# A change to a kernel

A Trainium2 kernel in Tile. Each change is traced through the code before it is run; then its result is given, and at the end why.

## The inputs

From the reference program:

~~~python
D_MODEL = 1024
BATCH = 1
SEQ = 512
DEPTH = 1
DEC_BATCH = 1
DEC_SEQ = 64
PAST_LEN = 128
CHUNK = 64
Q_BLOCK = 128
ROPE_THETA = 10000.0
NORM_EPS = 1e-6
NEG_INF = -1e30
MIX_WIDTH = D_MODEL
DIFF_HEADS = 4
DIFF_HEAD_DIM = 64
DIFF_WIDTH = DIFF_HEADS * 2 * DIFF_HEAD_DIM
MLA_HEADS = 4
MLA_Q_LORA = 256
MLA_KV_LORA = 128
MLA_NOPE = 128
MLA_ROPE = 64
MLA_V = 128
MLA_WIDTH = MLA_HEADS * MLA_V
MLA_SCALE = (MLA_NOPE + MLA_ROPE) ** -0.5
OFF_DQ = 0
OFF_DK = OFF_DQ + DIFF_WIDTH
OFF_DV = OFF_DK + DIFF_WIDTH
OFF_CQ = OFF_DV + DIFF_WIDTH
OFF_CKV = OFF_CQ + MLA_Q_LORA
OFF_KR = OFF_CKV + MLA_KV_LORA
IN_COLS = OFF_KR + MLA_ROPE
D_FF = 2816
CONV_W = 3
kernel_name = "hymba_diff_mla_convffn_stream_step"
_drawn_inputs = setup_inputs
def setup_inputs(seed: int = 0) -> dict:
    key = jax.random.key(seed)
    ks = jax.random.split(key, 32)
    f32 = jnp.float32
    def nrm(k, shape, scale=1.0):
        return jax.random.normal(k, shape, f32) * scale
    def gain(k, shape):
        return 1.0 + 0.05 * jax.random.normal(k, shape, f32)
    return {
        "x_prompt": nrm(ks[0], (BATCH, SEQ, D_MODEL)),
        "x_sample": nrm(ks[1], (DEC_BATCH, DEC_SEQ, D_MODEL)),
        "cache_diff_k": nrm(ks[2], (DEPTH, DEC_BATCH, PAST_LEN, DIFF_HEADS, 2, DIFF_HEAD_DIM)),
        "cache_diff_v": nrm(ks[3], (DEPTH, DEC_BATCH, PAST_LEN, DIFF_HEADS, 2 * DIFF_HEAD_DIM)),
        "cache_mla_ckv": nrm(ks[4], (DEPTH, DEC_BATCH, PAST_LEN, MLA_KV_LORA)),
        "cache_mla_krope": nrm(ks[5], (DEPTH, DEC_BATCH, PAST_LEN, MLA_ROPE)),
        "state_conv": nrm(ks[6], (DEPTH, DEC_BATCH, CONV_W - 1, D_FF)),
        "g_attn": gain(ks[7], (DEPTH, D_MODEL)),
        "w_in": nrm(ks[8], (DEPTH, D_MODEL, IN_COLS), D_MODEL ** -0.5),
        "lambda_q1": nrm(ks[9], (DEPTH, DIFF_HEAD_DIM), 0.1),
        "lambda_k1": nrm(ks[10], (DEPTH, DIFF_HEAD_DIM), 0.1),
        "lambda_q2": nrm(ks[11], (DEPTH, DIFF_HEAD_DIM), 0.1),
        "lambda_k2": nrm(ks[12], (DEPTH, DIFF_HEAD_DIM), 0.1),
        "g_diff_sub": gain(ks[13], (DEPTH, 2 * DIFF_HEAD_DIM)),
        "g_q_lora": gain(ks[14], (DEPTH, MLA_Q_LORA)),
        "w_q_b": nrm(ks[15], (DEPTH, MLA_Q_LORA, MLA_HEADS * (MLA_NOPE + MLA_ROPE)), MLA_Q_LORA ** -0.5),
        "g_kv_lora": gain(ks[16], (DEPTH, MLA_KV_LORA)),
        "w_kv_b": nrm(ks[17], (DEPTH, MLA_KV_LORA, MLA_HEADS * (MLA_NOPE + MLA_V)), MLA_KV_LORA ** -0.5),
        "w_out": nrm(ks[18], (DEPTH, MIX_WIDTH, D_MODEL), MIX_WIDTH ** -0.5),
        "g_ffn": gain(ks[19], (DEPTH, D_MODEL)),
        "w_up": nrm(ks[20], (DEPTH, D_MODEL, 2 * D_FF), D_MODEL ** -0.5),
        "w_conv": nrm(ks[21], (DEPTH, CONV_W, D_FF), CONV_W ** -0.5),
        "b_conv": nrm(ks[22], (DEPTH, D_FF), 0.01),
        "w_down": nrm(ks[23], (DEPTH, D_FF, D_MODEL), D_FF ** -0.5),
        "g_final": gain(ks[24], (D_MODEL,)),
    }
def setup_inputs(seed=0):
    import zlib
    import numpy as np
    out = dict(_drawn_inputs(seed))
    spreads = {}
    factors = {'lambda_q1': 18.539,
     'lambda_k1': 36.357,
     'g_q_lora': 8.0,
     'b_conv': 8.0,
     'lambda_q2': 8.0,
     'lambda_k2': 8.0}
    for name, (base, spread) in spreads.items():
        noise = np.random.default_rng([zlib.crc32(name.encode()), seed]).standard_normal(out[name].shape)
        drawn = base * np.exp(spread * noise) if base else spread * noise
        out[name] = __import__('jax').numpy.asarray(drawn.astype(out[name].dtype))
    for name, factor in factors.items():
        out[name] = (out[name] * factor).astype(out[name].dtype)
    return out
~~~

## The kernel

This version passes the check below.

~~~python
import math
from contextlib import ExitStack
import numpy as np
import concourse.bacc as bacc
import concourse.bass as bass
import concourse.tile as tile
from concourse import mybir
from concourse._compat import with_exitstack
from concourse.bass_utils import run_bass_kernel_spmd
F32 = mybir.dt.float32
F32R = mybir.dt.float32r
AF = mybir.ActivationFunctionType
ALU = mybir.AluOpType
AX = mybir.AxisListType
P = 128
D = 1024
KD = D // P
SEQ = 512
DEC = 64
PAST = 128
T = SEQ + DEC
TK = SEQ + PAST + DEC
HEADS = 4
DFF = 2816
NJ = DFF // P
CHUNK = 64
EPS = 1e-6
NEG = -1e30
LAM0 = 0.8 - 0.6 * math.exp(0.0)
MSCALE = 192.0 ** -0.5
DSCALE = 64.0 ** -0.5
GRP = ((0, 256), (256, 320))
SEGS = (4, 4, 4, 3, 3, 4)
V_GA, V_GF, V_GO = 0, 8, 16
V_GQ, V_GKV, V_GS = 24, 26, 27
V_CW, V_CB, V_ST = 28, 94, 116
V_LAM = 160
V_N = 160 + 256
@with_exitstack
def stream_step(ctx: ExitStack, tc: tile.TileContext, i, o):
    nc = tc.nc
    sb = ctx.enter_context(tc.tile_pool(name="sb", bufs=1))
    ps = ctx.enter_context(tc.tile_pool(name="ps", bufs=1, space=bass.MemoryType.PSUM))
    PS_BUFS = {"acc": 2, "S": 3, "T": 2, "O": 1}
    def psum(tag, name):
        return ps.tile([P, 512], F32, tag=tag, bufs=PS_BUFS[tag], name=name)
    def tmp(name, shape=(P, 580), tag="t", bufs=4, dt=F32):
        return sb.tile(list(shape), dt, tag=tag, bufs=bufs, name=name)
    def small(name, n, tag="sm"):
        return sb.tile([P, n], F32, tag=tag, bufs=16 if tag == "sm" else 8, name=name)
    def tt(out, a, b, op, eng=None):
        (eng or nc.vector).tensor_tensor(out=out, in0=a, in1=b, op=op)
    def stt(out, a, s, b, op0, op1):
        nc.vector.scalar_tensor_tensor(out=out, in0=a, scalar=s, in1=b, op0=op0, op1=op1)
    def split(hi, lo, src, eng=None):
        nc.scalar.copy(out=hi, in_=src)
        tt(lo, src, hi.bitcast(F32), ALU.subtract, eng)
    class Weights:
        def __init__(self, src, n, name):
            self.raw = sb.tile([P, 1024], F32, tag="wraw", bufs=3, name=name + "r")
            nc.sync.dma_start(out=self.raw[:, :n], in_=src)
            self.n = n
            self.name = name
            self.hi = self.lo = None
        def split(self, eng=None):
            n = self.n
            self.hi = sb.tile([P, 1024], F32R, tag="whi", bufs=4, name=self.name + "h")
            self.lo = sb.tile([P, 1024], F32R, tag="wlo", bufs=4, name=self.name + "l")
            split(self.hi[:, :n], self.lo[:, :n], self.raw[:, :n], eng)
            return self
    def mm3(out, w, wcols, x, xcols, k, first, last):
        wh, wl = w.hi[:, wcols], w.lo[:, wcols]
        xh, xl = x[0][k][:, xcols], x[1][k][:, xcols]
        nc.tensor.matmul(out, lhsT=wh, rhs=xh, start=first, stop=False)
        nc.tensor.matmul(out, lhsT=wh, rhs=xl, start=False, stop=False)
        nc.tensor.matmul(out, lhsT=wl, rhs=xh, start=False, stop=last)
    def gemm(out, w, woff, x, ks, xcols, m=P):
        for n, k in enumerate(ks):
            mm3(out, w, slice(woff + n * m, woff + (n + 1) * m), x, xcols, k,
                n == 0, n == len(ks) - 1)
    def quarters(name, dt=F32R):
        tiles = [sb.tile([P, 4, T], dt, tag="X", bufs=4, name=f"{name}{n}") for n in range(2)]
        return [tiles[k // 4][:, k % 4] for k in range(KD)], tiles
    vec = sb.tile([P, V_N], F32, tag="vec", name="vec")
    nc.sync.dma_start(out=vec, in_=i["vec"])
    ident = sb.tile([P, P], F32, tag="ident", name="ident")
    ones = sb.tile([P, P], F32, tag="ones", name="ones")
    mhalf = sb.tile([P, 1], F32, tag="mhalf", name="mhalf")
    nc.vector.memset(ones, 1.0)
    nc.vector.memset(mhalf, -0.5)
    def rsqrt_small(out, ms):
        tt(out, ms, mhalf[:ms.shape[0]].broadcast_to(list(ms.shape)), ALU.pow, nc.gpsimd)
    def norm_cols(sqs, cn, n, tag="acc", out=None):
        nt = (cn + P - 1) // P
        pc = psum(tag, "ncol")
        for t in range(nt):
            w = min(P, cn - t * P)
            for m, sq in enumerate(sqs):
                nc.tensor.matmul(pc[:w, t:t + 1], lhsT=sq[:, t * P:t * P + w], rhs=ones[:, 0:1],
                                 start=(m == 0), stop=(m == len(sqs) - 1))
        return norm_tail(pc, cn, n, out)
    def norm_tail(pc, cn, n, out=None):
        nt = (cn + P - 1) // P
        full = cn // P
        ms = small("ms", nt, "sn")
        if full < nt:
            nc.gpsimd.memset(ms[:, full:nt], 1.0)
            nc.vector.tensor_scalar(out=ms[:cn - full * P, full:nt], in0=pc[:cn - full * P, full:nt],
                                    scalar1=1.0 / n, scalar2=EPS, op0=ALU.mult, op1=ALU.add)
        nc.vector.tensor_scalar(out=ms[:, :full], in0=pc[:, :full], scalar1=1.0 / n, scalar2=EPS,
                                op0=ALU.mult, op1=ALU.add)
        rc = out if out is not None else small("rc", nt, "sn")
        rsqrt_small(rc[:, :nt], ms)
        return rc
    def spread(rc, c0, cn, tag="acc"):
        nt = (cn + P - 1) // P
        diag = tmp("diag", (P, 3, P), tag="ob", bufs=3)
        tt(diag[:, :nt, :], ident.unsqueeze(1).broadcast_to([P, nt, P]),
           rc[:, c0 // P:c0 // P + nt].unsqueeze(2).broadcast_to([P, nt, P]), ALU.mult)
        pb = psum(tag, "rbc")
        nc.tensor.matmul(pb[:, :cn], lhsT=ones, rhs=diag.rearrange("p a b -> p (a b)")[:, :cn],
                         start=True, stop=True)
        return pb
    warm = small("warm", 1)
    nc.scalar.activation(out=warm, in_=ones[:, 0:1], func=AF.Exp)
    (xh, xht), (xl, xlt) = quarters("xh"), quarters("xl")
    X = (xh, xl)
    xraw = sb.tile([P, KD, T], F32, tag="X3", name="xraw")
    w_k = []
    for k in range(KD):
        nc.sync.dma_start(out=xraw[:, k, :], in_=i["xT"][:, k, :])
        if k in (0, 3):
            w_k.append(Weights(i["w_in"][len(w_k)], 1024, f"wk{k}"))
    w_q = [Weights(i["w_in"][2], 1024, "wq0")]
    nc.sync.dma_start(out=ident, in_=i["ident"])
    sqt = sb.tile([P, KD, T], F32, tag="M", bufs=2, name="sqt")
    for k in range(KD):
        g = vec[:, V_GA + k:V_GA + k + 1]
        nc.scalar.activation(out=xh[k], in_=xraw[:, k, :], func=AF.Copy, scale=g)
        stt(xl[k], xraw[:, k, :], g, xh[k].bitcast(F32), ALU.mult, ALU.subtract)
        if k in (0, 3):
            w_k[k // 3].split()
        if k % 2 == 0:
            nc.scalar.activation(out=sqt[:, k, :], in_=xraw[:, k, :], func=AF.Square)
        else:
            tt(sqt[:, k, :], xraw[:, k, :], xraw[:, k, :], ALU.mult, nc.gpsimd)
            tt(sqt[:, k - 1, :], sqt[:, k - 1, :], sqt[:, k, :], ALU.add)
    cs = []
    for name in ("cos", "sin"):
        raw = tmp(name)
        nc.sync.dma_start(out=raw[:, :T], in_=i[name])
        cs.append(raw)
    w_q[0].split()
    w_q.append(Weights(i["w_in"][3], 1024, "wq1").split(nc.gpsimd))
    r_col = sb.tile([P, 5], F32, tag="rcol", name="r_col")
    norm_cols([sqt[:, k, :] for k in range(0, KD, 2)], T, D, "O", r_col)
    r_bc = sb.tile([P, T], F32, tag="r", name="r_bc")
    tabs = [tmp(name + "r", tag="rtab", bufs=2) for name in ("cos", "sin")]
    for c0, cn in GRP:
        pb = spread(r_col, c0, cn, "S")
        for n in range(2):
            tt(tabs[n][:, c0:c0 + cn], cs[n][:, c0:c0 + cn], pb[:, :cn], ALU.mult)
        nc.scalar.copy(out=r_bc[:, c0:c0 + cn], in_=pb[:, :cn])
    lv = vec[:, V_LAM:V_LAM + 256].rearrange("p (a b d) -> p a b d", a=2, b=2)
    lprod = tmp("lprod", (P, 2, 64), tag="rd", bufs=2)
    tt(lprod, lv[:, :, 0, :], lv[:, :, 1, :], ALU.mult)
    lsum = small("lsum", 2)
    nc.vector.tensor_reduce(out=lsum, in_=lprod, axis=AX.X, op=ALU.add)
    lexp = small("lexp", 2)
    nc.scalar.activation(out=lexp, in_=lsum, func=AF.Exp)
    nlam = sb.tile([P, 1], F32, tag="nlam", name="nlam")
    tt(nlam, lexp[:, 1:2], lexp[:, 0:1], ALU.subtract)
    nc.vector.tensor_scalar(out=nlam, in0=nlam, scalar1=-LAM0, scalar2=None, op0=ALU.add)
    gsub = sb.tile([P, 1], F32, tag="gsub", name="gsub")
    nc.vector.tensor_scalar(out=gsub, in0=vec[:, V_GS:V_GS + 1], scalar1=1.0 - LAM0, scalar2=None,
                            op0=ALU.mult)
    qkT = sb.tile([P, HEADS, T + TK], F32, tag="X3", name="qkT")
    qT = qkT[:, :, :T]
    kT = qkT[:, :, T:]
    vd = sb.tile([P, 6, 512], F32, tag="vd", name="vd")
    nc.sync.dma_start(out=kT[:, :, SEQ:SEQ + PAST], in_=i["c_dk"])
    nc.sync.dma_start(out=vd[:, 4, :], in_=i["c_dv"])
    def rope_evac(pa, c0, cn, ctab, stab, scale):
        out = []
        for tab in (ctab, stab):
            pr = tmp("pr", (P, 320), tag="rp", bufs=4)
            if scale is None:
                tt(pr[:, :cn], pa[:, :cn], tab[:, c0:c0 + cn], ALU.mult)
            else:
                stt(pr[:, :cn], pa[:, :cn], scale, tab[:, c0:c0 + cn], ALU.mult, ALU.mult)
            out.append(pr)
        return out
    def rope_pair(ws, x, ks, ctab, stab, stA, stB, scale, tags=("acc", "acc")):
        for g, (c0, cn) in enumerate(GRP):
            prods = []
            for n in range(2):
                acc = psum(tags[g], f"rp{n}")
                gemm(acc[:, :cn], ws[n], 0 if ws[0] is not ws[1] else n * len(ks) * P, x, ks,
                     slice(c0, c0 + cn))
                prods.append(rope_evac(acc, c0, cn, ctab, stab, scale))
            (ac, as_), (bc, bs) = prods
            tt(stA[:, c0:c0 + cn], ac[:, :cn], bs[:, :cn], ALU.subtract)
            tt(stB[:, c0:c0 + cn], bc[:, :cn], as_[:, :cn], ALU.add)
    def qk_pair(ws, pair, is_k, tags=("acc", "acc")):
        st = [tmp(f"st{n}") for n in range(2)]
        rope_pair(ws, X, range(KD), tabs[0], tabs[1], st[0], st[1], None if is_k else DSCALE, tags)
        for n in range(2):
            for hm in range(4):
                h, m = 2 * pair + hm // 2, hm % 2
                rows = slice(64 * m + 32 * n, 64 * m + 32 * n + 32)
                src = st[n][32 * hm:32 * hm + 32, :]
                if is_k:
                    nc.sync.dma_start(out=kT[rows, h, 0:SEQ], in_=src[:, 0:SEQ])
                    nc.sync.dma_start(out=kT[rows, h, SEQ + PAST:TK], in_=src[:, SEQ:T])
                else:
                    nc.sync.dma_start(out=qT[rows, h, :], in_=src[:, :T])
            if is_k:
                nc.sync.dma_start(out=o["kd"][2 * pair + n], in_=st[n][:, :T])
    def load_pair(idx):
        return [Weights(i["w_in"][idx + n], 1024, f"wi{idx + n}").split() for n in range(2)]
    qk_pair(w_k, 0, True, ("acc", "S"))
    qk_pair(w_q, 0, False, ("T", "acc"))
    lat = sb.tile([P, 2 * (2 * T + TK)], F32R, tag="M", bufs=2, name="lat")
    cq = lat[:, :4 * T].rearrange("p (s k t) -> p s k t", s=2, k=2)
    ckv = lat[:, 4 * T:].rearrange("p (s t) -> p s t", s=2)
    CQ = tuple([cq[:, n, k] for k in range(2)] for n in range(2))
    def latent(ws, n, gcol, outs, store):
        raws = []
        for w in ws:
            c = tmp("lc")
            for c0, cn in GRP:
                acc = psum("acc", "lacc")
                gemm(acc[:, :cn], w, 0, X, range(KD), slice(c0, c0 + cn))
                tt(c[:, c0:c0 + cn], acc[:, :cn], r_bc[:, c0:c0 + cn], ALU.mult)
            raws.append(c)
        for c0, cn in GRP:
            sqs = []
            for m, c in enumerate(raws):
                sq = tmp("lsq", (P, 320), tag="rp", bufs=4)
                nc.scalar.activation(out=sq[:, :cn], in_=c[:, c0:c0 + cn], func=AF.Square)
                sqs.append(sq)
            pb = spread(norm_cols(sqs, cn, n, "O"), 0, cn, "O")
            for m, c in enumerate(raws):
                stt(c[:, c0:c0 + cn], c[:, c0:c0 + cn], vec[:, gcol + m:gcol + m + 1], pb[:, :cn],
                    ALU.mult, ALU.mult)
        for m, c in enumerate(raws):
            for hi, lo, src in outs(m, c):
                split(hi, lo, src)
            if store is not None:
                nc.sync.dma_start(out=store, in_=c[:, :T])
    latent([Weights(i["w_in"][8 + n], 1024, f"wcq{n}").split() for n in range(2)], 256, V_GQ,
           lambda m, c: [(cq[:, 0, m, :], cq[:, 1, m, :], c[:, :T])], None)
    latent([Weights(i["w_in"][10], 1024, "wckv").split()], 128, V_GKV,
           lambda m, c: [(ckv[:, 0, 0:SEQ], ckv[:, 1, 0:SEQ], c[:, 0:SEQ]),
                         (ckv[:, 0, SEQ + PAST:TK], ckv[:, 1, SEQ + PAST:TK], c[:, SEQ:T])], o["ckv"])
    cc = tmp("cc", (P, P), tag="rd", bufs=2)
    nc.sync.dma_start(out=cc, in_=i["c_ckv"])
    split(ckv[:, 0, SEQ:SEQ + PAST], ckv[:, 1, SEQ:SEQ + PAST], cc)
    wv = [Weights(i["w_v"][n], 1024, f"wv{n}").split() for n in range(4)]
    xs = sb.tile([P, KD, P], F32R, tag="xs", name="xs")
    for n in range(2):
        nc.vector.tensor_copy(out=xs[:, 4 * n:4 * n + 4, 0:DEC], in_=xht[n][:, :, SEQ:T])
        nc.vector.tensor_copy(out=xs[:, 4 * n:4 * n + 4, DEC:P], in_=xlt[n][:, :, SEQ:T])
    for t in range(5):
        acc = psum("acc", "pv")
        for k in range(KD):
            wh = wv[k // 2].hi[:, (k % 2) * 512:(k % 2) * 512 + 512]
            wl = wv[k // 2].lo[:, (k % 2) * 512:(k % 2) * 512 + 512]
            a = xs[:, k, :] if t == 4 else xh[k][:, t * P:(t + 1) * P]
            nc.tensor.matmul(acc, lhsT=a, rhs=wh, start=(k == 0), stop=False)
            nc.tensor.matmul(acc, lhsT=a, rhs=wl, start=False, stop=(t == 4 and k == KD - 1))
            if t < 4:
                nc.tensor.matmul(acc, lhsT=xl[k][:, t * P:(t + 1) * P], rhs=wh, start=False,
                                 stop=(k == KD - 1))
        if t < 4:
            nc.scalar.activation(out=vd[:, t, :], in_=acc, func=AF.Copy, scale=r_col[:, t:t + 1])
        else:
            dst = vd[:DEC, 5, :]
            nc.scalar.copy(out=dst, in_=acc[DEC:P])
            tt(dst, dst, acc[:DEC], ALU.add)
            nc.scalar.activation(out=dst, in_=dst, func=AF.Copy, scale=r_col[:DEC, 4:5])
    nc.sync.dma_start(out=o["vp"], in_=vd[:, 0:4, :])
    nc.sync.dma_start(out=o["vs"], in_=vd[:DEC, 5, :])
    mixd = sb.tile([P, 2, HEADS, T], F32R, tag="M", bufs=2, name="mixd")
    def softmax(S, np_, nk, b, name):
        if b is not None:
            nc.vector.memset(S[0:64, nk - 64:nk], NEG)
        nmax = small("nmax", 1)
        nc.vector.tensor_reduce(out=nmax[:np_], in_=S[:np_, :nk], axis=AX.X, op=ALU.max, negate=True)
        p = sb.tile([P, 512], F32, tag="P", bufs=4, name=name)
        s = small("s", 1)
        nc.scalar.activation(out=p[:np_, :nk], in_=S[:np_, :nk], func=AF.Exp, bias=nmax[:np_],
                             accum_out=s[:np_])
        rs = small("rs", 1)
        nc.vector.reciprocal(out=rs[:np_], in_=s[:np_])
        return p, rs
    def transposed(a, nk, name):
        pt_ps = psum("T", "tp")
        pt = sb.tile([P, 512], F32, tag="PT", bufs=3, name=name)
        nb = (nk + P - 1) // P
        for n in range(nb):
            w = min(P, nk - n * P)
            nc.tensor.transpose(out=pt_ps[:w, n * P:n * P + P], in_=a[:, n * P:n * P + w],
                                identity=ident)
        full = nk // P * P
        nc.scalar.copy(out=pt[:, :full], in_=pt_ps[:, :full])
        if full < nk:
            nc.scalar.copy(out=pt[:nk - full, full:full + P], in_=pt_ps[:nk - full, full:full + P])
        return pt
    def diff_probs(score, nk, b):
        pr = []
        for m in range(2):
            S = psum("S", f"S{m}")
            score(S, m)
            pr.append(softmax(S, P, nk, b, f"p{m}"))
        (p0, r0), (p1, r1) = pr
        c1 = small("c1", 1)
        tt(c1, r1, nlam, ALU.mult)
        nc.vector.tensor_scalar(out=p0[:, :nk], in0=p0[:, :nk], scalar1=r0, scalar2=None, op0=ALU.mult)
        stt(p0[:, :nk], p1[:, :nk], c1, p0[:, :nk], ALU.mult, ALU.add)
        return transposed(p0, nk, "aT")
    def diff_block(h, b):
        nk = P * (b + 1)
        def score(S, m):
            nc.tensor.matmul(S[:, :nk], lhsT=qT[64 * m:64 * m + 64, h, b * P:(b + 1) * P],
                             rhs=kT[64 * m:64 * m + 64, h, 0:nk], start=True, stop=True)
        return diff_probs(score, nk, b)
    def diff_sample(pair):
        nk = PAST + DEC
        def score(S, m):
            for e in range(2):
                h = 2 * pair + e
                nc.tensor.matmul(S[64 * e:64 * e + 64, :nk], lhsT=qT[64 * m:64 * m + 64, h, SEQ:T],
                                 rhs=kT[64 * m:64 * m + 64, h, SEQ:TK], start=True, stop=True)
        return diff_probs(score, nk, None)
    def av_block(O, ocols, v, h, b, pt):
        for n in range(b + 1):
            nc.tensor.matmul(O[:, ocols], lhsT=v[:, n, h * P:(h + 1) * P], rhs=pt[:, n * P:(n + 1) * P],
                             start=(n == 0), stop=(n == b))
    def av_sample(O, ocols, v, h, pt):
        e = h % 2
        nc.tensor.matmul(O[:, ocols], lhsT=v[:, 4, h * P:(h + 1) * P], rhs=pt[:, 64 * e:64 * e + 64],
                         start=True, stop=False)
        nc.tensor.matmul(O[:, ocols], lhsT=v[:DEC, 5, h * P:(h + 1) * P],
                         rhs=pt[:DEC, P + 64 * e:P + 64 * e + 64], start=False, stop=True)
    def diff_norm(O, n, store):
        width = n * P
        ss = small("oss", n)
        for c in range(n):
            sq = tmp("osq", (P, P), tag="rd", bufs=2)
            nc.scalar.activation(out=sq, in_=O[:, c * P:(c + 1) * P], func=AF.Square,
                                 accum_out=ss[:, c:c + 1])
        ms = small("oms", n)
        nc.vector.tensor_scalar(out=ms, in0=ss, scalar1=1.0 / P, scalar2=EPS, op0=ALU.mult, op1=ALU.add)
        rn = small("orn", n)
        rsqrt_small(rn, ms)
        ob = sb.tile([P, 512], F32, tag="PT", bufs=3, name="ob")
        tt(ob[:, :width].rearrange("p (a b) -> p a b", b=P), O[:, :width].rearrange("p (a b) -> p a b", b=P),
           rn.unsqueeze(2).broadcast_to([P, n, P]), ALU.mult)
        ot = psum("T", "ot")
        for c in range(n):
            nc.tensor.transpose(out=ot[:, c * P:(c + 1) * P], in_=ob[:, c * P:(c + 1) * P], identity=ident)
        for hi, lo, cols in store:
            nc.scalar.activation(out=hi, in_=ot[:, cols], func=AF.Copy, scale=gsub)
            stt(lo, ot[:, cols], gsub, hi.bitcast(F32), ALU.mult, ALU.subtract)
    def av_tokens(O, orow, ocols, pts, n):
        for m, (lhsT, rhs) in enumerate(pts):
            nc.tensor.matmul(O[orow, ocols], lhsT=lhsT, rhs=rhs, start=(m == 0), stop=(m == n - 1))
    def diff_head(h):
        O = psum("O", "O")
        hc = slice(h * P, (h + 1) * P)
        for b in range(4):
            pt = diff_block(h, b)
            av_tokens(O, slice(0, P), slice(b * P, b * P + P),
                      [(pt[:, n * P:(n + 1) * P], vd[:, n, hc]) for n in range(b + 1)], b + 1)
        diff_norm(O, 4, [(mixd[:, 0, h, 0:SEQ], mixd[:, 1, h, 0:SEQ], slice(0, SEQ))])
    def diff_pair(pair):
        diff_head(2 * pair)
        diff_head(2 * pair + 1)
        pt = diff_sample(pair)
        O = psum("O", "Os")
        for e in range(2):
            h = 2 * pair + e
            hc = slice(h * P, (h + 1) * P)
            av_tokens(O, slice(64 * e, 64 * e + 64), slice(0, P),
                      [(pt[:, 64 * e:64 * e + 64], vd[:, 4, hc]),
                       (pt[:DEC, P + 64 * e:P + 64 * e + 64], vd[:DEC, 5, hc])], 2)
        diff_norm(O, 1, [(mixd[:, 0, 2 * pair + e, SEQ:T], mixd[:, 1, 2 * pair + e, SEQ:T],
                          slice(64 * e, 64 * e + 64)) for e in range(2)])
    diff_pair(0)
    qk_pair(load_pair(4), 1, True)
    qk_pair(load_pair(6), 1, False)
    wkr = Weights(i["w_kr"], 512, "wkr").split()
    krr = tmp("krr")
    for c0, cn in GRP:
        acc = psum("acc", "kracc")
        gemm(acc[:DEC, :cn], wkr, 0, X, range(KD), slice(c0, c0 + cn), m=DEC)
        nc.scalar.copy(out=krr[:DEC, c0:c0 + cn], in_=acc[:DEC, :cn])
    qn = sb.tile([P, HEADS, T], F32, tag="X", bufs=4, name="qn")
    qr = sb.tile([P, HEADS * T], F32R, tag="X", bufs=4, name="qr")
    qrp = qr[:, :HEADS * SEQ].rearrange("p (h t) -> p h t", h=HEADS)
    qrs = qr[:, HEADS * SEQ:]
    kr = sb.tile([P, 2, TK], F32R, tag="X", bufs=4, name="kr")
    knp = sb.tile([P, HEADS, SEQ], F32, tag="X", bufs=4, name="knp")
    kns = sb.tile([P, HEADS, PAST + DEC], F32, tag="kns", name="kns")
    krs = tmp("krs")
    nc.sync.dma_start(out=krs[0:32, :T], in_=krr[32:64, :T])
    nc.sync.dma_start(out=krs[32:64, :T], in_=krr[0:32, :T])
    ck, sk = tabs[0], tabs[1]
    kro = tmp("kro")
    tt(kro[:DEC, :T], krr[:DEC, :T], ck[:DEC, :T], ALU.mult)
    tt(krs[:DEC, :T], krs[:DEC, :T], sk[:DEC, :T], ALU.mult)
    tt(kro[0:32, :T], kro[0:32, :T], krs[0:32, :T], ALU.subtract)
    tt(kro[32:64, :T], kro[32:64, :T], krs[32:64, :T], ALU.add)
    nc.sync.dma_start(out=o["kr"], in_=kro[:DEC, :T])
    krd = tmp("krd", (P, TK), tag="krd", bufs=1)
    for e in range(2):
        rows = slice(64 * e, 64 * e + 64)
        nc.sync.dma_start(out=krd[rows, 0:SEQ], in_=kro[:DEC, 0:SEQ])
        nc.sync.dma_start(out=krd[rows, SEQ + PAST:TK], in_=kro[:DEC, SEQ:T])
        nc.sync.dma_start(out=krd[rows, SEQ:SEQ + PAST], in_=i["c_kr"])
    nc.scalar.copy(out=kr[:, 0, :], in_=krd)
    tt(kr[:DEC, 1, :], krd[:DEC], kr.bitcast(F32)[:DEC, 0, :], ALU.subtract)
    diff_pair(1)
    mtab = []
    for name in ("cos", "sin"):
        raw = tmp(name)
        nc.sync.dma_start(out=raw[:, :T], in_=i[name])
        mtab.append(raw)
    wr = Weights(i["w_qb"][:, 1024:], 512, "wqr").split()
    st = [tmp(f"qst{n}") for n in range(2)]
    rope_pair([wr, wr], CQ, range(2), mtab[0], mtab[1], st[0], st[1], MSCALE)
    for h in range(HEADS):
        qd = tmp("qd")
        for e in range(4):
            nc.sync.dma_start(out=qd[32 * e:32 * e + 32, :T], in_=st[e % 2][32 * h:32 * h + 32, :T])
        for dst, src in ((qrp[:, h, :], qd[:, :SEQ]), (qrs[:, h * DEC:(h + 1) * DEC], qd[:, SEQ:T])):
            nc.scalar.copy(out=dst, in_=src)
            tt(dst[DEC:P], src[DEC:P], dst.bitcast(F32)[DEC:P], ALU.subtract)
    wn = Weights(i["w_qb"][:, 0:1024], 1024, "wqn").split()
    for h in range(HEADS):
        for c0, cn in GRP:
            acc = psum("acc", "qnacc")
            gemm(acc[:, :cn], wn, h * 256, CQ, range(2), slice(c0, c0 + cn))
            nc.scalar.activation(out=qn[:, h, c0:c0 + cn], in_=acc[:, :cn], func=AF.Copy, scale=MSCALE)
    wkv = Weights(i["w_kvb"], 1024, "wkv").split()
    CK = ([ckv[:, 0]], [ckv[:, 1]])
    for h in range(HEADS):
        for c0, cn, dst in ((0, 256, knp), (256, 256, knp), (SEQ, PAST + DEC, kns)):
            acc = psum("acc", "knacc")
            gemm(acc[:, :cn], wkv, h * P, CK, range(1), slice(c0, c0 + cn))
            nc.scalar.copy(out=dst[:, h, c0 % SEQ:c0 % SEQ + cn], in_=acc[:, :cn])
    vm = sb.tile([P, 6, 512], F32, tag="vd", name="vm")
    for t in range(6):
        m = P if t < 5 else DEC
        a, b = ckv[:, 0, t * P:t * P + m], ckv[:, 1, t * P:t * P + m]
        acc = psum("acc", "vmacc")
        nc.tensor.matmul(acc[:m], lhsT=a, rhs=wkv.hi[:, 512:], start=True, stop=False)
        nc.tensor.matmul(acc[:m], lhsT=a, rhs=wkv.lo[:, 512:], start=False, stop=False)
        nc.tensor.matmul(acc[:m], lhsT=b, rhs=wkv.hi[:, 512:], start=False, stop=True)
        nc.scalar.copy(out=vm[:m, t, :], in_=acc[:m])
    mixm = sb.tile([P, 2, HEADS, T], F32R, tag="M", bufs=2, name="mixm")
    def mla_scores(S, h, b):
        nk = P * (b + 1)
        q = slice(b * P, b * P + P)
        nc.tensor.matmul(S[:, :nk], lhsT=qn[:, h, q], rhs=knp[:, h, :nk], start=True, stop=False)
        nc.tensor.matmul(S[:, :nk], lhsT=qrp[:, h, q], rhs=kr[:, 0, :nk], start=False, stop=False)
        nc.tensor.matmul(S[:, :nk], lhsT=qrp[:DEC, h, q], rhs=kr[:DEC, 1, :nk], start=False, stop=True)
    def mla_sample_scores(S, h):
        nk = PAST + DEC
        nc.tensor.matmul(S[:, :nk], lhsT=qrs[:, h * DEC:h * DEC + P], rhs=kr[:, 0, SEQ:TK], start=True, stop=False)
        nc.tensor.matmul(S[:, :nk], lhsT=qrs[:DEC, h * DEC:h * DEC + P], rhs=kr[:DEC, 1, SEQ:TK],
                         start=False, stop=False)
        for e in range(2):
            nc.tensor.matmul(S[64 * e:64 * e + 64, :nk], lhsT=qn[:, h + e, SEQ:T], rhs=kns[:, h + e, :],
                             start=False, stop=True)
    def mla_probs(S, nk, b):
        p, rs = softmax(S, P, nk, b, "pm")
        nc.vector.tensor_scalar(out=p[:, :nk], in0=p[:, :nk], scalar1=rs, scalar2=None, op0=ALU.mult)
        return transposed(p, nk, "pT")
    def mla_group(grp):
        c0, cn = GRP[grp]
        sampleT = None
        for h in range(HEADS):
            O = psum("O", "Om")
            for n, b in enumerate((2 * grp, 2 * grp + 1)):
                nk = P * (b + 1)
                S = psum("S", "Sm")
                mla_scores(S, h, b)
                av_block(O, slice(n * P, n * P + P), vm, h, b, mla_probs(S, nk, b))
            if grp == 1:
                if h % 2 == 0:
                    S = psum("S", "Sms")
                    mla_sample_scores(S, h)
                    sampleT = mla_probs(S, PAST + DEC, None)
                av_sample(O, slice(256, 320), vm, h, sampleT)
            ob = tmp("omb", (P, 320), tag="ob", bufs=3)
            nc.scalar.copy(out=ob[:, :cn], in_=O[:, :cn])
            split(mixm[:, 0, h, c0:c0 + cn], mixm[:, 1, h, c0:c0 + cn], ob[:, :cn])
    mla_group(0)
    mla_group(1)
    x1 = sb.tile([P, KD, T], F32, tag="X3", name="x1")
    nc.sync.dma_start(out=x1, in_=i["xT"])
    H2 = (quarters("h2h")[0], quarters("h2l")[0])
    def out_gemm(w, half, seg, x, ks, grp, f, tag="acc"):
        c0, cn = GRP[grp]
        acc = psum(tag, "yacc")
        gemm(acc[:, :cn], w, half, x, ks, slice(c0, c0 + cn))
        dst = x1[:, f, c0:c0 + cn]
        tt(dst, dst, acc[:, :cn], ALU.add)
    class Norm:
        def __init__(self, grp, name):
            self.c0, self.cn = GRP[grp]
            self.acc = tmp(name, (P, 320), tag="rtab", bufs=2)
            self.n = 0
        def add(self, f):
            src = x1[:, f, self.c0:self.c0 + self.cn]
            acc = self.acc[:, :self.cn]
            if self.n == 0:
                nc.scalar.activation(out=acc, in_=src, func=AF.Square)
            else:
                sq = tmp("nsq", (P, 320), tag="rd", bufs=2)
                nc.scalar.activation(out=sq[:, :self.cn], in_=src, func=AF.Square)
                tt(acc, acc, sq[:, :self.cn], ALU.add, nc.vector if f == 7 else nc.gpsimd)
            self.n += 1
        def finish(self):
            return spread(norm_cols([self.acc], self.cn, D, "O"), 0, self.cn, "O")
    MD = tuple([mixd[:, n, k] for k in range(HEADS)] for n in range(2))
    MM = tuple([mixm[:, n, k] for k in range(HEADS)] for n in range(2))
    for fp in range(4):
        w = Weights(i["w_out"][0, fp], 1024, f"wo{fp}").split()
        for e in range(2):
            for grp in range(2):
                out_gemm(w, e * 512, 0, MD, range(4), grp, 2 * fp + e)
    wo = [Weights(i["w_out"][1, fp], 1024, f"wp{fp}").split() for fp in range(4)]
    for grp in range(2):
        c0, cn = GRP[grp]
        nrm = Norm(grp, f"n2{grp}")
        for f in range(8):
            out_gemm(wo[f // 2], (f % 2) * 512, 1, MM, range(4), grp, f, ("T", "S")[grp])
            nrm.add(f)
        rn = nrm.finish()
        for k in range(KD):
            t = tmp("h2t", (P, 320), tag="rp", bufs=4)
            stt(t[:, :cn], x1[:, k, c0:c0 + cn], vec[:, V_GF + k:V_GF + k + 1], rn[:, :cn],
                ALU.mult, ALU.mult)
            split(H2[0][k][:, c0:c0 + cn], H2[1][k][:, c0:c0 + cn], t[:, :cn])
    cst = sb.tile([P, NJ, 4], F32, tag="cst", name="cst")
    zero = sb.tile([P, 2], F32, tag="zero", name="zero")
    nc.vector.memset(zero, 0.0)
    UP_TAGS = ("acc", "S")
    def up(j, act, slot):
        wg = Weights(i["w_up"][NJ + j], 1024, f"wg{j}").split()
        wu = Weights(i["w_up"][j], 1024, f"wu{j}").split()
        G = tmp("G", tag="rtab", bufs=2)
        nc.gpsimd.tensor_copy(out=G[:, 0:2], in_=zero)
        nc.gpsimd.tensor_copy(out=G[:, 514:516], in_=vec[:, V_ST + 2 * j:V_ST + 2 * j + 2])
        us = []
        for n, (c0, cn) in enumerate(GRP):
            acc = psum(("acc", "S")[n], "gacc")
            gemm(acc[:, :cn], wg, 0, H2, range(KD), slice(c0, c0 + cn))
            if n == 0:
                nc.scalar.copy(out=G[:, 2:258], in_=acc[:, :256])
            else:
                nc.scalar.copy(out=G[:, 258:514], in_=acc[:, :256])
                nc.scalar.copy(out=G[:, 516:580], in_=acc[:, 256:320])
        for n, (c0, cn) in enumerate(GRP):
            acc = psum(("acc", "S")[n], "uacc")
            gemm(acc[:, :cn], wu, 0, H2, range(KD), slice(c0, c0 + cn))
            us.append(acc)
        nc.gpsimd.tensor_copy(out=cst[:, j, 0:2], in_=G[:, 512:514])
        nc.gpsimd.tensor_copy(out=cst[:, j, 2:4], in_=G[:, 578:580])
        cw = [vec[:, V_CW + 3 * j + n:V_CW + 3 * j + n + 1] for n in range(3)]
        cb = vec[:, V_CB + j:V_CB + j + 1]
        c = tmp("conv", tag="t", bufs=4)
        nc.vector.tensor_scalar(out=c[:, :578], in0=G[:, 0:578], scalar1=cw[0], scalar2=cb,
                                op0=ALU.mult, op1=ALU.add)
        stt(c[:, :578], G[:, 1:579], cw[1], c[:, :578], ALU.mult, ALU.add)
        stt(c[:, :578], G[:, 2:580], cw[2], c[:, :578], ALU.mult, ALU.add)
        a = tmp("silu", tag="t", bufs=4)
        nc.scalar.activation(out=a[:, :578], in_=c[:, :578], func=AF.Silu)
        tt(c[:, 0:256], a[:, 0:256], us[0][:, :256], ALU.mult)
        tt(c[:, 256:512], a[:, 256:512], us[1][:, :256], ALU.mult)
        tt(c[:, 512:576], a[:, 514:578], us[1][:, 256:320], ALU.mult)
        split(act[:, 0, slot, :], act[:, 1, slot, :], c[:, :T])
    def down_w(s, base, fp):
        n = SEGS[s]
        return Weights(i[f"w_dn{s}"][fp], 2 * n * P, f"wd{s}{fp}").split()
    def down(s, act, last):
        n = SEGS[s]
        A = tuple([act[:, m, k] for k in range(n)] for m in range(2))
        if not last:
            for fp in range(4):
                w = down_w(s, 0, fp)
                for e in range(2):
                    for grp in range(2):
                        out_gemm(w, e * n * P, 2, A, range(n), grp, 2 * fp + e, tag="T")
            return
        ws = [down_w(s, 0, fp) for fp in range(4)]
        for grp in range(2):
            c0, cn = GRP[grp]
            nrm = Norm(grp, f"nf{grp}")
            for f in range(8):
                out_gemm(ws[f // 2], (f % 2) * n * P, 2, A, range(n), grp, f, tag=("acc", "S")[grp])
                nrm.add(f)
            rn = nrm.finish()
            for f in range(8):
                y = x1[:, f, c0:c0 + cn]
                stt(y, y, vec[:, V_GO + f:V_GO + f + 1], rn[:, :cn], ALU.mult, ALU.mult)
                nc.sync.dma_start(out=o["y"][f, :, c0:c0 + cn], in_=y)
    acts = []
    j = 0
    for s, n in enumerate(SEGS):
        act = sb.tile([P, 2, n, T], F32R, tag="M", bufs=2, name=f"act{s}")
        acts.append(act)
        for slot in range(n):
            up(j, act, slot)
            j += 1
        if s > 0:
            down(s - 1, acts[s - 1], False)
    nc.sync.dma_start(out=o["conv"], in_=cst)
    down(len(SEGS) - 1, acts[-1], True)
def _tables():
    inv = (np.float32(10000.0) ** (-np.arange(32, dtype=np.float32) * np.float32(2.0 / 64))).astype(np.float32)
    pos = np.concatenate([np.arange(SEQ), PAST + np.arange(DEC)]).astype(np.float32)
    ang = (pos[:, None] * inv[None, :]).astype(np.float32).astype(np.float64)
    cos = np.tile(np.cos(ang).T, (4, 1))
    sin = np.tile(np.sin(ang).T, (4, 1))
    f = lambda a: np.ascontiguousarray(a.astype(np.float32))
    return f(cos), f(sin)
def _ktiles(w):
    k, n = w.shape
    return np.ascontiguousarray(w.reshape(k // P, P, n).transpose(1, 0, 2)).reshape(P, -1)
def _layout(a):
    a = {k: np.asarray(v) for k, v in a.items()}
    d = {}
    x = np.concatenate([a["x_prompt"][0], a["x_sample"][0]], 0)
    d["xT"] = np.ascontiguousarray(x.T.reshape(KD, P, T).transpose(1, 0, 2))
    w_in = a["w_in"][0]
    tiles = []
    for pair in range(2):
        for off in (512, 0):
            for half in range(2):
                cols = np.concatenate([off + (4 * pair + hm) * 64 + 32 * half + np.arange(32)
                                       for hm in range(4)])
                tiles.append(w_in[:, cols])
    tiles += [w_in[:, 1536:1664], w_in[:, 1664:1792], w_in[:, 1792:1920]]
    d["w_in"] = np.stack([_ktiles(t) for t in tiles])
    d["w_kr"] = _ktiles(w_in[:, 1920:1984])
    wv = _ktiles(w_in[:, 1024:1536]).reshape(P, 4, 1024)
    d["w_v"] = np.ascontiguousarray(wv.transpose(1, 0, 2))
    wq = a["w_q_b"][0].reshape(256, 4, 192)
    nope = [_ktiles(wq[:, h, :128]) for h in range(4)]
    rope = [_ktiles(wq[:, :, 128 + 32 * n:160 + 32 * n].reshape(256, 128)) for n in range(2)]
    d["w_qb"] = np.ascontiguousarray(np.concatenate(nope + rope, 1))
    wk = a["w_kv_b"][0].reshape(128, 4, 256)
    d["w_kvb"] = np.ascontiguousarray(np.concatenate([wk[:, :, :128].reshape(128, 512),
                                                      wk[:, :, 128:].reshape(128, 512)], 1))
    wo = a["w_out"][0].reshape(2, 4, P, 4, 2, P)
    d["w_out"] = np.ascontiguousarray(wo.transpose(0, 3, 2, 4, 1, 5)).reshape(2, 4, P, 1024)
    wu = a["w_up"][0].reshape(KD, P, 2 * NJ, P)
    d["w_up"] = np.ascontiguousarray(wu.transpose(2, 1, 0, 3)).reshape(2 * NJ, P, 1024)
    wd = a["w_down"][0].reshape(NJ, P, 4, 2, P)
    j = 0
    for s, n in enumerate(SEGS):
        d[f"w_dn{s}"] = np.ascontiguousarray(wd[j:j + n].transpose(2, 1, 3, 0, 4)).reshape(4, P, 2 * n * P)
        j += n
    d["c_dk"] = np.ascontiguousarray(a["cache_diff_k"][0, 0].transpose(2, 3, 1, 0)).reshape(P, 4, PAST)
    d["c_dv"] = np.ascontiguousarray(a["cache_diff_v"][0, 0]).reshape(PAST, 512)
    d["c_ckv"] = np.ascontiguousarray(a["cache_mla_ckv"][0, 0].T)
    d["c_kr"] = np.ascontiguousarray(a["cache_mla_krope"][0, 0].T)
    fm = lambda v: v.reshape(-1, P).T
    lam = np.concatenate([a["lambda_q1"][0], a["lambda_k1"][0], a["lambda_q2"][0], a["lambda_k2"][0]])
    d["vec"] = np.ascontiguousarray(np.concatenate([
        fm(a["g_attn"][0]), fm(a["g_ffn"][0]), fm(a["g_final"]), fm(a["g_q_lora"][0]),
        fm(a["g_kv_lora"][0]), fm(a["g_diff_sub"][0]),
        a["w_conv"][0].reshape(3, NJ, P).transpose(2, 1, 0).reshape(P, -1),
        fm(a["b_conv"][0]),
        a["state_conv"][0, 0].reshape(2, NJ, P).transpose(2, 1, 0).reshape(P, -1),
        np.tile(lam[None], (P, 1))], 1))
    d["cos"], d["sin"] = _tables()
    d["ident"] = np.eye(P, dtype=np.float32)
    return d
_OUTS = {"kd": (4, P, T), "vp": (P, 4, 512), "vs": (DEC, 512), "ckv": (P, T), "kr": (DEC, T),
         "conv": (P, NJ, 4), "y": (KD, P, T)}
def kernel(**inputs):
    arrays = {"in_" + k: v for k, v in _layout(inputs).items()}
    nc = bacc.Bacc("TRN2", target_bir_lowering=False, num_devices=1)
    ins = {k[3:]: nc.dram_tensor(k, v.shape, mybir.dt.from_np(v.dtype), kind="ExternalInput").ap()
           for k, v in arrays.items()}
    outs = {k: nc.dram_tensor("out_" + k, s, F32, kind="ExternalOutput").ap() for k, s in _OUTS.items()}
    with tile.TileContext(nc) as tc:
        stream_step(tc, ins, outs)
    r = run_bass_kernel_spmd(nc, [arrays], core_ids=[0])
    g = {k: np.asarray(r.results[0]["out_" + k]) for k in _OUTS}
    y = g["y"].reshape(D, T).T
    kd = g["kd"].reshape(2, 2, 4, 32, T).transpose(4, 0, 2, 1, 3).reshape(T, 4, 2, 64)
    vp = g["vp"].transpose(1, 0, 2).reshape(SEQ, 4, 128)
    vs = g["vs"].reshape(DEC, 4, 128)
    ckv = g["ckv"].T
    kr = g["kr"].T
    conv = g["conv"].transpose(2, 1, 0).reshape(4, DFF)
    c = np.ascontiguousarray
    return (c(y[None, :SEQ]), c(y[None, SEQ:]),
            c(kd[None, None, :SEQ]), c(vp[None, None]), c(ckv[None, None, :SEQ]), c(kr[None, None, :SEQ]),
            c(conv[None, None, :2]),
            c(kd[None, None, SEQ:]), c(vs[None, None]), c(ckv[None, None, SEQ:]), c(kr[None, None, SEQ:]),
            c(conv[None, None, 2:]))
~~~

## The check

Each version is built for the chip and then run in the instruction-level simulator with its race detector on. The run must end, and the outputs must be finite and agree with the reference within bounds. A version can fail by a data race, a semaphore race, a deadlock, NaN or inf, wrong values, a read of memory that it has not written, or a refusal by the build. The simulator fills memory that was never written with NaN and refuses most reads of bytes that still belong to an earlier tile. Tile gives a tile its slot at its first write; tiles of one tag take their slots in the order in which the code first writes them, while other ready work may be reordered; a deadlock over slots is found when the kernel is built.

## Change 1, to the kernel above

~~~diff
--- before.py
+++ after.py
@@ -282,18 +282,20 @@
     nc.sync.dma_start(out=o["vp"], in_=vd[:, 0:4, :])
     nc.sync.dma_start(out=o["vs"], in_=vd[:DEC, 5, :])
     mixd = sb.tile([P, 2, HEADS, T], F32R, tag="M", bufs=2, name="mixd")
-    def softmax(S, np_, nk, b, name):
-        if b is not None:
-            nc.vector.memset(S[0:64, nk - 64:nk], NEG)
-        nmax = small("nmax", 1)
-        nc.vector.tensor_reduce(out=nmax[:np_], in_=S[:np_, :nk], axis=AX.X, op=ALU.max, negate=True)
-        p = sb.tile([P, 512], F32, tag="P", bufs=4, name=name)
-        s = small("s", 1)
-        nc.scalar.activation(out=p[:np_, :nk], in_=S[:np_, :nk], func=AF.Exp, bias=nmax[:np_],
-                             accum_out=s[:np_])
-        rs = small("rs", 1)
-        nc.vector.reciprocal(out=rs[:np_], in_=s[:np_])
-        return p, rs
+    def softmax(S, nk, masked, sums, name):
+        m = sums.shape[1]
+        Sv = S[:, :m * nk].rearrange("p (m k) -> p m k", m=m)
+        if masked:
+            nc.vector.memset(Sv[0:64, :, nk - 64:nk], NEG)
+        nmax = small("nmax", 2)
+        nc.vector.tensor_reduce(out=nmax[:, :m], in_=Sv, axis=AX.X, op=ALU.max, negate=True)
+        ps_ = []
+        for n in range(m):
+            p = sb.tile([P, 512], F32, tag="P", bufs=4, name=name)
+            nc.scalar.activation(out=p[:, :nk], in_=Sv[:, n], func=AF.Exp, bias=nmax[:, n:n + 1],
+                                 accum_out=sums[:, n:n + 1])
+            ps_.append(p)
+        return ps_
     def transposed(a, nk, name):
         pt_ps = psum("T", "tp")
         pt = sb.tile([P, 512], F32, tag="PT", bufs=3, name=name)
@@ -307,32 +309,38 @@
         if full < nk:
             nc.scalar.copy(out=pt[:nk - full, full:full + P], in_=pt_ps[:nk - full, full:full + P])
         return pt
-    def diff_probs(score, nk, b):
-        pr = []
-        for m in range(2):
-            S = psum("S", f"S{m}")
-            score(S, m)
-            pr.append(softmax(S, P, nk, b, f"p{m}"))
-        (p0, r0), (p1, r1) = pr
-        c1 = small("c1", 1)
-        tt(c1, r1, nlam, ALU.mult)
-        nc.vector.tensor_scalar(out=p0[:, :nk], in0=p0[:, :nk], scalar1=r0, scalar2=None, op0=ALU.mult)
-        stt(p0[:, :nk], p1[:, :nk], c1, p0[:, :nk], ALU.mult, ALU.add)
+    def diff_probs(score, nk, masked, sums):
+        if nk <= 256:
+            S = psum("S", "S")
+            for m in range(2):
+                score(S[:, m * nk:(m + 1) * nk], m)
+            p0, p1 = softmax(S, nk, masked, sums, "p")
+        else:
+            pr = []
+            for m in range(2):
+                S = psum("S", "S")
+                score(S[:, :nk], m)
+                pr += softmax(S, nk, masked, sums[:, m:m + 1], "p")
+            p0, p1 = pr
+        c1 = small("c1", 2)
+        nc.vector.reciprocal(out=c1[:, 0:1], in_=sums[:, 1:2])
+        stt(c1[:, 1:2], sums[:, 0:1], nlam, c1[:, 0:1], ALU.mult, ALU.mult)
+        stt(p0[:, :nk], p1[:, :nk], c1[:, 1:2], p0[:, :nk], ALU.mult, ALU.add)
         return transposed(p0, nk, "aT")
-    def diff_block(h, b):
+    def diff_block(h, b, sums):
         nk = P * (b + 1)
         def score(S, m):
-            nc.tensor.matmul(S[:, :nk], lhsT=qT[64 * m:64 * m + 64, h, b * P:(b + 1) * P],
+            nc.tensor.matmul(S, lhsT=qT[64 * m:64 * m + 64, h, b * P:(b + 1) * P],
                              rhs=kT[64 * m:64 * m + 64, h, 0:nk], start=True, stop=True)
-        return diff_probs(score, nk, b)
-    def diff_sample(pair):
+        return diff_probs(score, nk, True, sums)
+    def diff_sample(pair, sums):
         nk = PAST + DEC
         def score(S, m):
             for e in range(2):
                 h = 2 * pair + e
-                nc.tensor.matmul(S[64 * e:64 * e + 64, :nk], lhsT=qT[64 * m:64 * m + 64, h, SEQ:T],
+                nc.tensor.matmul(S[64 * e:64 * e + 64], lhsT=qT[64 * m:64 * m + 64, h, SEQ:T],
                                  rhs=kT[64 * m:64 * m + 64, h, SEQ:TK], start=True, stop=True)
-        return diff_probs(score, nk, None)
+        return diff_probs(score, nk, False, sums)
     def av_block(O, ocols, v, h, b, pt):
         for n in range(b + 1):
             nc.tensor.matmul(O[:, ocols], lhsT=v[:, n, h * P:(h + 1) * P], rhs=pt[:, n * P:(n + 1) * P],
@@ -343,7 +351,7 @@
                          start=True, stop=False)
         nc.tensor.matmul(O[:, ocols], lhsT=v[:DEC, 5, h * P:(h + 1) * P],
                          rhs=pt[:DEC, P + 64 * e:P + 64 * e + 64], start=False, stop=True)
-    def diff_norm(O, n, store):
+    def diff_norm(O, n, sums, store):
         width = n * P
         ss = small("oss", n)
         for c in range(n):
@@ -351,7 +359,9 @@
             nc.scalar.activation(out=sq, in_=O[:, c * P:(c + 1) * P], func=AF.Square,
                                  accum_out=ss[:, c:c + 1])
         ms = small("oms", n)
-        nc.vector.tensor_scalar(out=ms, in0=ss, scalar1=1.0 / P, scalar2=EPS, op0=ALU.mult, op1=ALU.add)
+        s0 = sums[:, :, 0]
+        stt(ms, s0, EPS, s0, ALU.mult, ALU.mult)
+        stt(ms, ss, 1.0 / P, ms, ALU.mult, ALU.add)
         rn = small("orn", n)
         rsqrt_small(rn, ms)
         ob = sb.tile([P, 512], F32, tag="PT", bufs=3, name="ob")
@@ -369,15 +379,17 @@
     def diff_head(h):
         O = psum("O", "O")
         hc = slice(h * P, (h + 1) * P)
+        sums = sb.tile([P, 4, 2], F32, tag="sums", bufs=3, name="sums")
         for b in range(4):
-            pt = diff_block(h, b)
+            pt = diff_block(h, b, sums[:, b])
             av_tokens(O, slice(0, P), slice(b * P, b * P + P),
                       [(pt[:, n * P:(n + 1) * P], vd[:, n, hc]) for n in range(b + 1)], b + 1)
-        diff_norm(O, 4, [(mixd[:, 0, h, 0:SEQ], mixd[:, 1, h, 0:SEQ], slice(0, SEQ))])
+        diff_norm(O, 4, sums, [(mixd[:, 0, h, 0:SEQ], mixd[:, 1, h, 0:SEQ], slice(0, SEQ))])
     def diff_pair(pair):
         diff_head(2 * pair)
         diff_head(2 * pair + 1)
-        pt = diff_sample(pair)
+        sums = sb.tile([P, 1, 2], F32, tag="sums", bufs=3, name="ssums")
+        pt = diff_sample(pair, sums[:, 0])
         O = psum("O", "Os")
         for e in range(2):
             h = 2 * pair + e
@@ -385,7 +397,7 @@
             av_tokens(O, slice(64 * e, 64 * e + 64), slice(0, P),
                       [(pt[:, 64 * e:64 * e + 64], vd[:, 4, hc]),
                        (pt[:DEC, P + 64 * e:P + 64 * e + 64], vd[:DEC, 5, hc])], 2)
-        diff_norm(O, 1, [(mixd[:, 0, 2 * pair + e, SEQ:T], mixd[:, 1, 2 * pair + e, SEQ:T],
+        diff_norm(O, 1, sums, [(mixd[:, 0, 2 * pair + e, SEQ:T], mixd[:, 1, 2 * pair + e, SEQ:T],
                           slice(64 * e, 64 * e + 64)) for e in range(2)])
     diff_pair(0)
     qk_pair(load_pair(4), 1, True)
@@ -459,6 +471,7 @@
         nc.tensor.matmul(acc[:m], lhsT=a, rhs=wkv.lo[:, 512:], start=False, stop=False)
         nc.tensor.matmul(acc[:m], lhsT=b, rhs=wkv.hi[:, 512:], start=False, stop=True)
         nc.scalar.copy(out=vm[:m, t, :], in_=acc[:m])
+    SCALE_ENG = nc.vector
     mixm = sb.tile([P, 2, HEADS, T], F32R, tag="M", bufs=2, name="mixm")
     def mla_scores(S, h, b):
         nk = P * (b + 1)
@@ -475,8 +488,12 @@
             nc.tensor.matmul(S[64 * e:64 * e + 64, :nk], lhsT=qn[:, h + e, SEQ:T], rhs=kns[:, h + e, :],
                              start=False, stop=True)
     def mla_probs(S, nk, b):
-        p, rs = softmax(S, P, nk, b, "pm")
-        nc.vector.tensor_scalar(out=p[:, :nk], in0=p[:, :nk], scalar1=rs, scalar2=None, op0=ALU.mult)
+        sums = small("msum", 1)
+        p, = softmax(S, nk, b is not None, sums, "p")
+        rs = small("mrs", 1)
+        nc.vector.reciprocal(out=rs, in_=sums)
+        SCALE_ENG.tensor_scalar(out=p[:, :nk], in0=p[:, :nk], scalar1=rs, scalar2=1.0, op0=ALU.mult,
+                                op1=ALU.mult)
         return transposed(p, nk, "pT")
     def mla_group(grp):
         c0, cn = GRP[grp]
~~~

### Trace

1. Hunks in order.
- `softmax`: takes `m` score maps side by side in one PSUM tile through view `Sv`; one memset, one max-reduce into `nmax` [P,2], `m` Exp activations into tag "P" tiles; sums go to the caller's `sums`; the reciprocal leaves.
- `diff_probs`: for `nk <= 256` one "S" tile takes both maps at columns `m*nk`; otherwise two tiles as before. `p0` is no longer divided by its sum; `c1` becomes [P,2].
- `diff_block`, `diff_sample`: the score matmuls write the slice handed in.
- `diff_norm`: `ms = ss/128 + EPS*s0*s0`.
- `diff_head`, `diff_pair`: new SBUF tag "sums", bufs 3, shapes [P,4,2] and [P,1,2].
- `mla_probs`: `msum`, `mrs` in tag "sm"; scale with `scalar2=1.0` on VectorE.

2. Which calls take the shared-tile branch? `nk = P*(b+1)`: b=0 gives 128, b=1 gives 256, b=2 gives 384, b=3 gives 512; the sample gives 192. So b=0, b=1 and the sample share one tile. Widths 256, 512 and 384 columns all fit the [P,512] fp32 tile, which is one 2 KiB bank.

3. First trip, h=0, b=0. The loop `for m in range(2): score(S[:, m * nk:(m + 1) * nk], m)` issues two matmuls back to back.
- m=0: `lhsT=qT[0:64, 0, 0:128]`, `rhs=kT[0:64, 0, 0:128]`, output `S[:, 0:128]`.
- m=1: `lhsT=qT[64:128, 0, 0:128]`, `rhs=kT[64:128, 0, 0:128]`, output `S[:, 128:256]`.
Both have K=64 and M=128, so both write partitions 0 to 127, all four quadrants, of the same bank.

4. Does the second `start=True` spoil the first map? The Trainium skill, "PSUM — Partial Sum Buffer", states that the first-matmul flag clears written-bits over the bank and the written quadrants but leaves data in place. Each matmul here is `start=True, stop=True`, and nothing accumulates onto columns 0:128 afterwards. The data of m=0 survives, so accumulation is not the issue.

5. Are the two writes in different row tiles? The Trainium skill, "TensorE: Matmul & The Clock Gate", states that the row of a tile position follows the start partition of `lhsT` and `rhs`, that matmuls in distinct row groups run concurrently with starts a few ns apart, and that matmuls start and end in program order. m=0 starts at partition 0 and m=1 at partition 64: rows 0 and 64. Program order for start and end does not keep their PSUM writes apart in time.

6. Is that allowed in one bank? The PSUM page named in step 4 states that different row tiles cannot access one bank at the same time, that software must synchronize them, and that two such writes of one tiling mode into one bank and quadrant raise a collision error; a different address in the same bank and quadrant still collides. Disjoint columns 0:128 and 128:256 therefore give no protection.

7. What orders the two writes? They share no bytes, and no instruction of another engine lies between them: the memset and reduce of `softmax` come after both. Tile serializes same-bank pairs of two different engines, but gives two TensorE instructions queue order only, which is not enough across row tiles. No line of the diff adds a dependency. In the passing code `S = psum("S", f"S{m}")` stood inside the loop, so each m had its own tile, and two live tiles never share a bank; moving that allocation out of the loop removes the separation. This is a PSUM bank conflict, met at the first call of `diff_block`.

8. The same pair recurs. b=1: columns 0:256 and 256:512, rows 0 and 64. Sample: m=0 writes `S[0:64, 0:192]` and `S[64:128, 0:192]` from row 0; m=1 then writes `S[0:64, 192:384]` and `S[64:128, 192:384]` from row 64, the same quadrants again. For b=2 and b=3 the `else` branch allocates inside the loop, and the two rows land in two banks.

9. Arithmetic. Before: A = p0/s0 + nlam·p1/s1. After: `c1[:,1:2] = s0·nlam·(1/s1)`, then `p0 + c1·p1` = s0·A. The O rows are query tokens, so O' = s0·O per partition, and ss' = s0²·ss. `ms = s0²·(ss/128 + EPS)`, hence `rn = 1/(s0·sqrt(ss/128+EPS))` with s0 ≥ 1, and O'·rn equals the old value. In the sample, partitions 64e to 64e+63 are head e's queries in both `S` and `O`, matching `sums[:,0,0]`. The algebra holds.

10. Overflow? `lsum` is a 64-term sum with per-term spread 1.85·3.64 ≈ 6.7, so about 54 overall; `nlam` may be very large. The new factor s0 is at most 512, so ss grows by at most 2.6e5 over the passing value. The drawn values are not printed, so overflow is possible but cannot be established.

11. Reads of new tiles. `sums[:, b, 0:2]` is written by `accum_out` in both branches (m=2 together, or `sums[:, m:m + 1]` each) before the reciprocal reads column 1. `s0 = sums[:, :, 0]` is read after all four b. `nmax[:, n:n + 1]` reads only columns below `m`, which the reduce wrote. `c1[:,0:1]` is written before its read. `Sv` covers only matmul-written columns. No unwritten byte is read.

12. Mask and operands. `Sv[0:64, :, nk - 64:nk]` masks the last 64 keys of each map on partitions 0 to 63, as before; it is an fp32 VectorE write to PSUM. The `stt` calls take SBUF inputs that all start at partition 0. The `tensor_scalar` in `mla_probs` has one pointer scalar and one immediate and multiplies by 1.0.

13. Slots. "P" holds two live tiles of four. "sums" holds one per head and is released after `diff_norm`, with three slots. "S" uses fewer tiles than before, and "sm" has 16 slots for short-lived tiles. SBUF grows by three padded slots of a 32-byte tile; the total is not formed here. No slot cycle appears.

14. Weighing. Values, slots and initialisation close. Overflow is only possible. The unordered writes from row tiles 0 and 64 into one bank occur on every schedule at h=0, b=0, before any attention output exists. The forecast is a PSUM bank conflict, reported as a data race.

Verdict before the run: it fails with a data race (chance of passing: 12 in 100).

### Result

The version failed with a data race.

~~~text
PsumBankConflict: PSUM bank conflict (core 0): PE WRITE(S_892) and the earlier PE WRITE(S_892) both use PSUM bank 3, partitions 0-31, and nothing orders them: the earlier instruction is PE instruction #490 and engine PE is only synchronized with PE instructions through #449. PSUM collision: two Tensor Engine matmuls from different row tiles (stationary operands at SBUF partitions 0 and 64, tiling mode 64x128) write the same PSUM bank quadrant (partitions 0-127 and 0-127) without ordering. The PE array runs different row tiles of one tiling mode concurrently; on trn2 this is NRT error 1004 (PSUM_COLLISION) at 4 or more fp32 columns per matmul and silently wrong sums at 1-2 columns.
Prior Instruction I-893 :  PE Matmult wait:S[DMAHW1_49]>=64 out=[dt.float32@S_892_set:[[512, 128], [1, 128]]] in=[dt.float32@qkT_196_set+576:[[5120, 64], [1, 128]], dt.float32@qkT_196_set:[[5120, 64], [1, 128]]] start_tensor_calc=True stop_tensor_calc=True tile_size=(64, 128) tile_position=(0, 0)  update:S[PE_49]++1
Current Instruction I-894 :  PE Matmult wait:S[DMAHW0_49]>=112 out=[dt.float32@S_892_set+128:[[512, 128], [1, 128]]] in=[dt.float32@qkT_196_set+328256:[[5120, 64], [1, 128]], dt.float32@qkT_196_set+327680:[[5120, 64], [1, 128]]] start_tensor_calc=True stop_tensor_calc=True tile_size=(64, 128) tile_position=(64, 0)  update:S[PE_49]++1
~~~

## Trying a fix

Step 7 of the trace found this fault: I-893 and I-894 are its m=0 and m=1 writes to S_892, bank 3, stationary partitions 0 and 64; PE #490 exceeds the synchronized #449. A data-dependent instruction on another engine between them can supply order while retaining the shared tile.

~~~diff
--- before.py
+++ after.py
@@ -314,4 +314,6 @@
             S = psum("S", "S")
             for m in range(2):
+                if m:
+                    nc.vector.tensor_copy(out=S[:, nk:nk + 1], in_=S[:, nk - 1:nk])
                 score(S[:, m * nk:(m + 1) * nk], m)
             p0, p1 = softmax(S, nk, masked, sums, "p")
~~~

The copy reads map 0's last column and writes map 1's first, so VectorE waits for all m=0 matmuls and m=1 waits for VectorE, the sample's two halves included. The start=True write then replaces the copied column. No tile or bank is added. The remaining risks are the overflow named in step 10 and a second fault hidden behind the first; both look small. Chance of passing: 86 in 100.

The patched version passed the check.

The run confirms that the patched version passes with b=0, b=1 and the sample still sharing one tile; it was not run on a chip. The fault is cured: the copy's read and write order the pair by bytes, and each copied value is overwritten. Given up is the overlap of the two row tiles in these calls, and one VectorE instruction is added per call. The `else` branch needs no mending, since it has one tile per map.

## Why change 1 failed

The rule comes from the Trainium skill, "PSUM — Partial Sum Buffer": different row tiles of one tiling mode must not write one bank and quadrant without synchronization, even at disjoint columns. Before the change, `S = psum("S", f"S{m}")` inside the loop protected the pair, since two live tiles never share a bank. A chip would be harmed whenever the two writes overlap in time: at 128 columns the page gives error 1004 (not run on a chip).

The trace in hindsight. The forecast before the first run was right, and steps 5 to 7 decided it. Step 10 left overflow open because the input values are not printed; the patched version keeps the same `c1` and `ms` arithmetic and passed, so the outputs stay finite for these inputs. That pass also supports steps 9 and 11, the shared-tile reads included. The b=1 and sample pairs of step 8 were not reported by the failing run, whose message covers b=0; the patched line stands in the loop that all three use, so no run shows those pairs failing alone.

To carry over. When a change packs several matmul outputs into one PSUM tile, compare the start partitions of their `lhsT` and `rhs`. If they are different row tiles of one tiling mode writing the same quadrants, they need separate banks or an order between the writes, such as a dependency through an instruction of another engine; disjoint columns do not help.
